# A change to a kernel

A Trainium2 kernel in raw Bass. Each change is traced through the code before it is run; then its result is given, and at the end why.

## The inputs

From the reference program:

~~~python
D_MODEL = 1024
BATCH = 1
SEQ = 256
DEPTH = 4
MEM_LEN = 256
N_MIXERS = 3
MIX_W = 3 * D_MODEL // 4
XATTN_HEADS = 4
XATTN_W = D_MODEL - MIX_W
XATTN_HD = XATTN_W // XATTN_HEADS
DA_HD = 64
DA_HEADS = MIX_W // (2 * DA_HD)
Q_BLOCK = 128
N_BUCKETS = 32
MAX_DISTANCE = 128
HG_DK = 128
HG_HEADS = MIX_W // HG_DK
HG_DV = MIX_W // HG_HEADS
HG_CHUNK = 64
CONV_W = 3
D_FF = ((8 * D_MODEL // 3 + 255) // 256) * 256
LN_EPS = 1e-5
ALPHA = (2 * DEPTH) ** 0.25
BETA = (8 * DEPTH) ** -0.25
N_ATTN = (DEPTH + 2) // 3
N_HGRN = (DEPTH + 1) // 3
N_CONV = DEPTH // 3
ATTN_IN = 3 * MIX_W + XATTN_W
HGRN_IN = 5 * MIX_W + XATTN_W
CONV_IN = 3 * MIX_W + XATTN_W
kernel_name = 'hybrid_diffattn_hgrn2_shortconv_encoder'
_drawn_inputs = setup_inputs
def setup_inputs(seed: int = 0) -> dict:
    key = jax.random.key(seed)
    ks = jax.random.split(key, 18)
    def nrm(k, shape, scale):
        return jax.random.normal(k, shape, jnp.float32) * scale
    return {
        'x': nrm(ks[0], (BATCH, SEQ, D_MODEL), 1.0),
        'mem': nrm(ks[1], (BATCH, MEM_LEN, D_MODEL), 1.0),
        'rel_bias': nrm(ks[2], (N_BUCKETS, DA_HEADS), 0.5),
        'attn_w_in': nrm(ks[3], (N_ATTN, D_MODEL, ATTN_IN), D_MODEL ** -0.5),
        'attn_lambda': nrm(ks[4], (N_ATTN, 4, DA_HD), 0.1),
        'attn_subln': 1.0 + nrm(ks[5], (N_ATTN, 2 * DA_HD), 0.02),
        'hgrn_w_in': nrm(ks[6], (N_HGRN, D_MODEL, HGRN_IN), D_MODEL ** -0.5),
        'hgrn_lower_bound': 1.0 + nrm(ks[7], (DEPTH, 2, MIX_W), 0.1),
        'hgrn_norm': 1.0 + nrm(ks[8], (N_HGRN, MIX_W), 0.02),
        'conv_w_in': nrm(ks[9], (N_CONV, D_MODEL, CONV_IN), D_MODEL ** -0.5),
        'conv_w': nrm(ks[10], (N_CONV, CONV_W, MIX_W), CONV_W ** -0.5),
        'mem_w_kv': nrm(ks[11], (DEPTH, D_MODEL, 2 * XATTN_W), D_MODEL ** -0.5),
        'w_o': nrm(ks[12], (DEPTH, D_MODEL, D_MODEL), BETA * D_MODEL ** -0.5),
        'ln_gain': 1.0 + nrm(ks[13], (DEPTH, 2, D_MODEL), 0.02),
        'ln_bias': nrm(ks[14], (DEPTH, 2, D_MODEL), 0.02),
        'ffn_w_up': nrm(ks[15], (DEPTH, D_MODEL, 2 * D_FF), D_MODEL ** -0.5),
        'ffn_conv': nrm(ks[16], (DEPTH, CONV_W, 2 * D_FF), CONV_W ** -0.5),
        'ffn_w_down': nrm(ks[17], (DEPTH, D_FF, D_MODEL), BETA * D_FF ** -0.5),
    }
def setup_inputs(seed=0):
    import zlib
    import numpy as np
    out = dict(_drawn_inputs(seed))
    spreads = {}
    factors = {'attn_subln': 8.0, 'hgrn_lower_bound': 8.0, 'hgrn_norm': 25.421}
    for name, (base, spread) in spreads.items():
        noise = np.random.default_rng([zlib.crc32(name.encode()), seed]).standard_normal(out[name].shape)
        drawn = base * np.exp(spread * noise) if base else spread * noise
        out[name] = __import__('jax').numpy.asarray(drawn.astype(out[name].dtype))
    for name, factor in factors.items():
        out[name] = (out[name] * factor).astype(out[name].dtype)
    return out
~~~

## The kernel

This version passes the check below. Parts that the changes do not touch are left out, as marked.

~~~python
import math
from contextlib import ExitStack
import numpy as np
import concourse.bass as bass
from concourse import mybir
P = 128
SEQ = 256
D = 1024
KT = D // P
TT = SEQ // P
DEPTH = 4
MIX = 768
HEADS = MIX // P
PAIRS = HEADS // 2
XH = 4
XHD = 64
XW = XH * XHD
HD = 64
NB = 32
MAXD = 128
DFF = 2816
GROUPS = DFF // (2 * P)
UPT = 2 * DFF // P
EPS = 1e-5
ALPHA = (2 * DEPTH) ** 0.25
UNIT = 8 * P
WARM_UP = 2
WARM_X = (2, 2)
WARM_NORM = 6
RAW, SPLIT, AHEAD = 5, 5, 4
LEVELS = 8
ALU = mybir.AluOpType
ACT = mybir.ActivationFunctionType
F32 = mybir.dt.float32
F32R = mybir.dt.float32r
U8 = mybir.dt.uint8
AX = mybir.AxisListType.X
def layer_kind(layer):
    return ("attn", "hgrn", "conv")[layer % 3]
def make_schedule():
    chunks, items = [], []
    rounded = set()
    def round_early(u):
        rounded.add(u)
        items.append(("hi", u))
    def split_units(u):
        items.extend([("lo", u)] if u in rounded else [("hi", u), ("lo", u)])
    late = []
    LATER = {"UA": "taps", "UB": "taps"}
    def chunk(form, role, layer, index, between=(), after=(), held=False):
        c = len(chunks)
        chunks.append((form, role, layer, index))
        levels = role in ("FF", "FB", "HQ", "HV", "HG")
        split_units(2 * c + AHEAD)
        items.append(("half", c, 0))
        if levels:
            round_early(2 * c + 1 + AHEAD)
        items.extend(between)
        items.extend(late)
        late.clear()
        if role in LATER:
            late.append((LATER[role], c))
        if not held and c:
            split_units(2 * c + 1 + AHEAD)
        items.append(("half", c, 1))
        if levels:
            round_early(2 * c + 2 + AHEAD)
        items.extend(after)
    items.append(("turn", "x", 0))
    items.append(("turn", "x", 1))
    for u in range(AHEAD):
        split_units(u)
    norms = 0
    for layer in range(DEPTH):
        kind = layer_kind(layer)
        it = lambda name, *a: (name, layer, *a)
        chunk("F", "XQ", layer, 0)
        if layer == 0:
            items.append(("turn", "mem", 0))
            split_units(1 + AHEAD)
        if kind == "attn":
            order = [("F", "QK", h) for h in range(HEADS)] + [("T", "V", 0), ("T2", "V", 1), ("T2", "V", 2)]
            at = {0: [it("xlog", 0), it("xlog", 1)], 1: [it("xexp", 0)], 2: [it("xexp", 1), it("xprob", 0)],
                  3: [it("xprob", 1)], 5: [it("log", 0), it("log", 1), it("xturn", 0)],
                  6: [it("exp", 0), it("xpv", 0)], 7: [it("exp", 1), it("prob", 0), it("xturn", 1)],
                  8: [it("prob", 1), it("xpv", 1)], 9: [it("turnw", 0), it("log", 2), it("log", 3)],
                  10: [it("exp", 2)], 11: [it("turnw", 1), it("exp", 3), it("prob", 2)],
                  12: [it("prob", 3)], 13: [it("turnw", 2), it("log", 4), it("log", 5), it("pv", 0), it("pv", 1)],
                  14: [it("ms", 0), it("exp", 4)], 15: [it("turnw", 3), it("tok", 0), it("exp", 5), it("prob", 4)],
                  16: [it("scale", 0), it("prob", 5)], 18: [it("turnw", 4), it("pv", 2), it("pv", 3), it("turnw", 5)],
                  19: [it("pv", 4), it("pv", 5), it("ms", 1), it("tok", 1), it("ms", 2)], 20: [it("scale", 1), it("tok", 2)],
                  21: [it("scale", 2)]}
            at[14].append(("seed", 2 * layer, 0))
            at[16].append(("seed", 2 * layer, 1))
            if layer == 0:
                order[1:1] = [("F", "KM", 0), ("T", "VM", 0)]
                at = {h + 4: row for h, row in at.items()}
                at[0], at[1] = [("turn", "mem", 1)], [("bias_rows",)]
                at[5].append(("prepare",))
        elif kind == "conv":
            order = [("F", "CG", 0), ("F", "CG", 1), ("F", "CB", 0), ("F", "CG", 2), ("F", "CG", 3), ("F", "CB", 1),
# ... lines 102 to 132 left out
        for n, (form, role, index) in enumerate(order):
# ... lines 134 to 175 left out
    return chunks, [i for i in items if i[0] not in ("hi", "lo") or i[1] < units]
def trunk_kernel(nc, stream, x, mem, rel_bias, ln, lam, subln, lower, hnorm, cconv, fconv,
                 ident_c, onehot_c, masks_c, out):
    chunks, items = make_schedule()
# ... lines 180 to 187 left out
    for c, (form, role, layer, index) in enumerate(chunks):
# ... lines 189 to 192 left out
    for c, (form, role, layer, index) in enumerate(chunks):
        if role in ("V", "HV"):
# ... lines 195 to 213 left out
    EARLY_TURNS = {(m, 1) for m in range(2 * DEPTH - 1)}
# ... lines 215 to 221 left out
    norm_chunk = {}
# ... lines 223 to 231 left out
        elif name in ("turn", "xturn"):
# ... lines 233 to 236 left out
        elif name in ("turnw", "bias_rows"):
# ... lines 238 to 246 left out
        elif name in ("xpv", "scale", "hpv") or (name == "pv" and item[2] % 2 == 0):
# ... lines 248 to 259 left out
    with ExitStack() as ctx:
        def sb(name, shape, dt=F32):
            return ctx.enter_context(nc.sbuf_tensor(name, shape, dt))
        def sem(name):
            return ctx.enter_context(nc.semaphore(name))
        PAIR = [ctx.enter_context(nc.psum_tensor(f"pair{b}", [P, 2, 512], F32)) for b in range(2)]
        PROJ, SIDE = [t[:, 0, :] for t in PAIR], [t[:, 1, :] for t in PAIR]
        ACC_PAIR = [ctx.enter_context(nc.psum_tensor(f"acc{b}", [P, 2, 512], F32)) for b in range(2)]
        ACC = [t[:, i, :] for t in ACC_PAIR for i in range(2)]
        raw = sb("raw", [P, RAW, UNIT])
        w_hi = sb("w_hi", [P, SPLIT, UNIT], F32R)
        w_lo = sb("w_lo", [P, SPLIT, UNIT], F32R)
# ... lines 272 to 285 left out
        with ExitStack() as place:
            def here(name, shape, dt=F32):
                return place.enter_context(nc.sbuf_tensor(name, shape, dt))
            prob = here("prob", [P, 2, 2, 2, SEQ])
            xprobT = here("xprobT", [P, 2, 2, SEQ])
        with ExitStack() as place:
            gate = here("gate", [P, PAIRS, 512])
            OD = here("od", [P, PAIRS, 2, 2, P])
        kept = sb("kept", [P, 12 * 256])
        with ExitStack() as place:
            y_tok = here("y_tok", [P, TT, D])
            gT_hi = here("gT_hi", [P, 2, 2, SEQ], F32R)
            gT_lo = here("gT_lo", [P, 2, 2, SEQ], F32R)
# ... lines 299 to 310 left out
            here("beside_y", [P, TT, D])
            qk = here("qk", [P, 2, 2, SEQ])
            lg = here("lg", [P, 2, 2, 2, SEQ])
            a_out = here("a_out", [P, PAIRS, 512])
            here("beside_bias", [P, 512 + HEADS * 384])
            probT = here("probT", [P, HEADS, 2, SEQ])
            a_sq = here("a_sq", [P, PAIRS, 512])
        qd = sb("qd", [P, 2, HEADS, SEQ])
        ke = sb("ke", [P, 2, HEADS, SEQ])
        tot = sb("tot", [P, 2, HEADS * SEQ])
        QD, KE, TOT = [[t[:, d] for d in range(2)] for t in (qd, ke, tot)]
        q0 = sb("q0", [P, HEADS, SEQ])
        ksum = sb("ksum", [P, HEADS, SEQ])
        DG = sb("dg", [P, PAIRS, 2, 2, P])
        with ExitStack() as place:
            zeros = here("zeros", [P, 512])
        sig = sb("sig", [P, 2, 512])
        ident = sb("ident", [P, P])
        masks = sb("masks", [P, LEVELS, P], U8)
        fconv_w = sb("fconv_w", [P, DEPTH, 3, UPT])
        stats = sb("stats", [P, TT, 2, 6])
        mean_var = sb("mean_var", [P, TT, 2])
        var_eps = sb("var_eps", [P, TT])
        rstd = sb("rstd", [P, TT])
        minus_half = sb("minus_half", [P, 4])
        ones_col = sb("ones_col", [P, 1])
        cconv_w = sb("cconv_w", [P, 3, HEADS])
        hnorm_w = sb("hnorm_w", [P, HEADS])
        subln_w = sb("subln_w", [P, 2])
        lam_dot = sb("lam_dot", [P, 2, 2])
        lam_exp = sb("lam_exp", [P, 2, 2])
        minus_lam = sb("minus_lam", [P, 2])
        sub_gain = sb("sub_gain", [P, 2])
        lower_w = sb("lower_w", [P, DEPTH, 2 * HEADS])
        lb_max = sb("lb_max", [P, 2 * HEADS])
        lb = sb("lb", [P, 2 * HEADS])
        one_lb = sb("one_lb", [P, 2 * HEADS])
        row_max = sb("row_max", [P, 2, 4])
        neg_max = sb("neg_max", [P, 2, 4])
        row_sum = sb("row_sum", [P, 2, 4])
        row_inv = sb("row_inv", [P, 2, 4])
        ms_sum = sb("ms_sum", [P, PAIRS, 4])
        ms_eps = sb("ms_eps", [P, PAIRS, 4])
        ms_r = sb("ms_r", [P, PAIRS, 4])
        def level_keys(p):
            return ex[:].rearrange("p a b c s -> p (a b c s)")[:, p * 512:(p + 1) * 512]
        def crossed(of, lower, start, count, b):
            other = HEADS * SEQ
            return bass.AP(tensor=of, offset=lower * other + start,
                           ap=[[2 * other, P], [2 * b, count // (2 * b)], [b + (1 - 2 * lower) * other, 2], [1, b]])
        def block_parts(of, p, b, upper, count):
            other = HEADS * SEQ
            return bass.AP(tensor=of, offset=2 * p * SEQ + upper * b,
                           ap=[[2 * other, P], [other + (1 - 2 * upper) * b, 2], [2 * b, SEQ // b],
                               [1 if count else 0, b]])
        def head_out(layer, p):
            return QD[0][:, 2 * p:2 * p + 2, :].rearrange("p h s -> p (h s)") if layer == 1 else a_out[:, p, :]
        def head_sq(layer, p):
            return QD[1][:, 2 * p:2 * p + 2, :].rearrange("p h s -> p (h s)") if layer == 1 else a_sq[:, p, :]
        raw_landed = [sem(f"raw_landed{i}") for i in range(RAW)]
        hi_ready, lo_ready, unit_done = sem("hi_ready"), sem("lo_ready"), sem("unit_done")
        first_hi, first_lo = sem("first_hi"), sem("first_lo")
        acc_done, seeded = sem("acc_done"), sem("seeded")
        x_landed = [sem("x_landed0"), sem("x_landed1a"), sem("x_landed1b")]
        mem_landed, ident_landed = sem("mem_landed"), sem("ident_landed")
        table_landed, small_landed, bias_landed, rows_out = sem("table_landed"), sem("small_landed"), sem("bias_landed"), sem("rows_out")
        gains_landed, out_landed = sem("gains_landed"), sem("out_landed")
        consts_ready = sem("consts_ready")
        turned, turn_hi, turn_lo = sem("turned"), sem("turn_hi"), sem("turn_lo")
        rows_done, rows_ready = sem("rows_done"), sem("rows_ready")
        xq_lower = sem("xq_lower")
        xq_ready, km_ready, vm_ready = sem("xq_ready"), sem("km_ready"), sem("vm_ready")
        qk_ready, v_ready, value_done = sem("qk_ready"), sem("v_ready"), sem("value_done")
        logits_done, max_ready, exp_ready, prob_ready = sem("logits_done"), sem("max_ready"), sem("exp_ready"), sem("prob_ready")
        xprob_ready = sem("xprob_ready")
        prob_turned, probT_ready = sem("prob_turned"), sem("probT_ready")
        xprob_turned, xprobT_ready = sem("xprob_turned"), sem("xprobT_ready")
        pv_done, xpv_done, sq_ready = sem("pv_done"), sem("xpv_done"), sem("sq_ready")
        ms_eps_ready, ms_r_ready, tok_ready = sem("ms_eps_ready"), sem("ms_r_ready"), sem("tok_ready")
        scale_done, scale_hi, scale_read, mix_ready, xmix_ready = sem("scale_done"), sem("scale_hi"), sem("scale_read"), sem("mix_ready"), sem("xmix_ready")
        lower_out, hid_ready, cv_ready, conv_ready, silu_ready, g_ready = sem("lower_out"), sem("hid_ready"), sem("cv_ready"), sem("conv_ready"), sem("silu_ready"), sem("g_ready")
        var_ready, rstd_ready, x_ready = sem("var_ready"), sem("rstd_ready"), sem("x_ready")
        sig_ready, sig_used, off_ready = sem("sig_ready"), sem("sig_used"), sem("off_ready")
# ... lines 394 to 400 left out
        scratch = nc.dram_tensor("bias_scratch", [HEADS, 512], F32, kind="Internal").ap()
        out_dram = out.rearrange("b (t p) d -> p (b t) d", p=P)
        x_dram = x.rearrange("b (t p) d -> p (b t) d", p=P)
        mem_dram = mem.rearrange("b (t p) d -> p (b t) d", p=P)
        small = [(onehot, onehot_c), (table, rel_bias), (masks_in, masks_c), (fconv_w, fconv),
                 (cconv_w, cconv), (hnorm_w, hnorm), (subln_w, subln), (lower_w, lower)]
        SMALL = 16 * (len(small) - 2 + 1)
        def first_of(layer, roles):
            return next(c for c, ch in enumerate(chunks) if ch[2] == layer and ch[1] in roles)
        load_gains = {}
        for layer in range(DEPTH):
            load_gains[first_of(layer, ("XQ",)) + 8] = 2 * layer
            load_gains[first_of(layer, ("UA",)) + 8] = 2 * layer + 1
        def act_of(form, role, layer, index):
            if role in ("KM", "VM"):
                return [lambda k, s: memT_hi[:, k, s], lambda k, s: memT_lo[:, k, s]]
            if role == "WO":
                return [lambda k, s: mixT_hi[:, 2 * index[1] + k, s], lambda k, s: mixT_lo[:, 2 * index[1] + k, s]]
            if role == "DN":
                g = index[1] % 2
                return [lambda k, s: gT_hi[:, g, k, s], lambda k, s: gT_lo[:, g, k, s]]
            return [lambda k, s: xT_hi[:, k, s], lambda k, s: xT_lo[:, k, s]]
        def norms_before(layer, role):
            return 2 * layer + (1 if role in ("UA", "UB") else 0)
        def proj_read(n):
            c = proj_chunk[n]
            form, role, layer, index = chunks[c]
            u = role_ord[c]
            return {"XQ": lambda: (xq_ready, u + 1), "KM": lambda: (km_ready, u + 1), "VM": lambda: (vm_ready, u + 1),
                    "QK": lambda: (qk_ready, u + 1), "V": lambda: (v_ready, value_ord[layer, index] + 1),
                    "HV": lambda: (v_ready, value_ord[layer, index] + 1),
                    "UA": lambda: (hid_ready, 2 * u + 1), "UB": lambda: (hid_ready, 2 * u + 2),
                    "FF": lambda: (sig_ready, sig_ord[c] + 1), "FB": lambda: (sig_ready, sig_ord[c] + 1),
                    "HQ": lambda: (sig_used, sig_ord[c] + 1), "HG": lambda: (sig_used, sig_ord[c] + 1),
                    "CG": lambda: (prod_ready, u + 1), "CB": lambda: (gb_read, u + 1)}[role]()
        def values_of(layer, p):
            return value_ord[layer, 0 if p == 0 else 2] + 1
        def logits_read(n):
            return (exp_ready if logit_name[n] == "xlog" else max_ready), n + 1
# ... lines 440 to 456 left out
        def scale_hi_count(layer, p):
            return sum(1 for i in items if i[0] == "scale" and layer_kind(i[1]) == "attn" and i[1:] <= (layer, p))
        def x_count(m, t, h):
            return 2 * (TT * m + t) + h + 1
        def side_bank(pos, k=0):
            return SIDE[side_ord[pos, k][0]]
        def turn_bank(pos, b):
            return ACC[b] if items[pos][1:3] in EARLY_TURNS else side_bank(pos, b)
        def turn_parts(item):
            return range(2) if len(item) == 3 else item[3:]
        block = ctx.enter_context(nc.Block())
        @block.sync
        def _(sp):
            sp.dma_start(x_tok[:, 0], x_dram[:, 0]).then_inc(x_landed[0], 16)
            sp.dma_start(ident[:], ident_c).then_inc(ident_landed, 16)
            for h in range(2):
                at = slice(h * 512, (h + 1) * 512)
                sp.dma_start(x_tok[:, 1, at], x_dram[:, 1, at]).then_inc(x_landed[1 + h], 16)
            def load_unit(u):
                sp.dma_start(raw[:, u % RAW, :], stream[u // 2, :, (u % 2) * UNIT:(u % 2 + 1) * UNIT]).then_inc(
                    raw_landed[u % RAW], 16)
            for u in range(4):
                load_unit(u)
            for dst, src in small[:2]:
                sp.dma_start(dst[:], src).then_inc(table_landed, 16)
            load_unit(4)
            sp.dma_start(y_tok[:], mem_dram).then_inc(mem_landed, 16)
            def load_small(n):
                if n < len(small):
                    dst, src = small[n]
                    sp.dma_start(dst[:], src).then_inc(small_landed, 16)
                elif n == len(small):
                    sp.dma_start(lam_w[:], bass.AP(tensor=lam.tensor, offset=0, ap=[[0, P], [1, 2 * 4 * HD]])).then_inc(
                        small_landed, 16)
            def load_bias():
                sp.dma_start(bias[:], bass.AP(tensor=scratch.tensor, offset=1,
                                              ap=[[1, P], [512, HEADS], [1, 384]])).then_inc(bias_landed, 16)
            for u in range(RAW, 2 * nchunks):
                c = u // 2
                sp.wait_ge(lo_ready, u - RAW + 1)
                load_unit(u)
                load_small(2 + u - RAW)
                if u % 2 == 0 and c in load_gains:
                    m = load_gains[c]
                    if m >= 1:
                        sp.wait_ge(x_ready, x_count(m - 1, 1, 1))
                    sp.dma_start(gains[:], bass.AP(tensor=ln.tensor, offset=m * 2 * D,
                                                   ap=[[0, P], [1, 2 * D]])).then_inc(gains_landed, 16)
                if u == RAW + 6:
                    sp.wait_ge(rows_ready, 1)
                    sp.dma_start(scratch, bias_rows[:]).then_inc(rows_out, 16)
                if u == RAW + 8:
                    sp.wait_ge(rows_out, 16)
                    load_bias()
                if u == 2 * first_of(2, ("CG",)) + 16:
                    sp.wait_ge(x_ready, x_count(3, 1, 1))
                    load_bias()
            for t in range(TT):
                for h in range(2):
                    at = slice(h * 512, (h + 1) * 512)
                    sp.wait_ge(x_ready, x_count(2 * DEPTH - 1, t, h))
                    sp.dma_start(out_dram[:, t, at], x_tok[:, t, at]).then_inc(out_landed, 16)
            sp.wait_ge(out_landed, 16 * 2 * TT)
        @block.tensor
        def _(pe):
            def side(pos, k=0):
                b, n = side_ord[pos, k]
                if n:
                    pe.wait_ge(*side_read(b, n - 1))
                return SIDE[b]
            def logits_banks(pos):
                n = logit_ord[pos]
                if n >= 2:
                    pe.wait_ge(*logits_read(n - 2))
                return ACC[2 * (n % 2)], ACC[2 * (n % 2) + 1]
            def half(c, i, pos, begun=False):
                form, role, layer, index = chunks[c]
                a_hi, a_lo = act_of(*chunks[c])
                chunks_of_sum = 4 if role == "WO" else GROUPS
                final = form == "O" and index[0] == chunks_of_sum - 1
                held = form == "O" and index[0] == chunks_of_sum - 2
                if c == 0:
                    pe.wait_ge(*(hi_ready, 2) if i else (first_hi, 1))
                else:
                    pe.wait_ge(lo_ready, 2 * c + (2 if final or c in early else i + 1))
# ... lines 542 to 564 left out
                if role in ("UA", "UB") and (begun or c in early):
# ... lines 566 to 578 left out
                    if not begun:
                        if i == 0:
                            last.then_inc(unit_done, 2)
                        return
                elif role in ("UA", "UB") or c in conv_wide | xq_wide:
# ... lines 584 to 601 left out
                elif c == 0:
                    bank, every = PROJ[0][:, i * SEQ:(i + 1) * SEQ], slice(0, SEQ)
                    for k4 in (0, KT // 2):
# ... lines 605 to 611 left out
                        if k4 == 0:
                            pe.wait_ge(*(lo_ready, 2) if i else (first_lo, 1))
                        elif i == 0:
                            pe.wait_ge(lo_ready, 1)
# ... lines 616 to 618 left out
                elif form == "F":
# ... lines 620 to 622 left out
                    for k in range(first, end):
                        at = slice(k * P, (k + 1) * P)
                        if i == 0 and k == KT // 2 and role != "KM":
                            pe.wait_ge(turn_lo, xT_turned)
                        pe.matmul(bank, w_hi[:, slot, at], a_hi(k, every), start=(k == 0), stop=False)
                        pe.matmul(bank, w_hi[:, slot, at], a_lo(k, every), start=False, stop=False)
                        last = pe.matmul(bank, w_lo[:, slot, at], a_hi(k, every), start=False, stop=(k == KT - 1))
                elif form == "T2":
                    for t in range(TT):
                        n, tok = proj_ord[c] - (index - 1) + t, slice(t * P, (t + 1) * P)
                        if (index, i, t) == (1, 0, 1):
                            pe.wait_ge(*proj_read(n - 2))
                        for j in range(2):
                            k, at = 4 * (index - 1) + 2 * i + j, slice(j * 512, (j + 1) * 512)
                            pe.matmul(PROJ[n % 2], a_hi(k, tok), w_hi[:, slot, at], start=(k == 0), stop=False)
                            pe.matmul(PROJ[n % 2], a_hi(k, tok), w_lo[:, slot, at], start=False, stop=False)
                            last = pe.matmul(PROJ[n % 2], a_lo(k, tok), w_hi[:, slot, at], start=False, stop=(k == KT - 1))
                        if (index, i, t) == (2, 1, 0):
                            last.then_inc(value_done, 1)
                elif form == "T":
                    bank = PROJ[proj_ord[c] % 2]
                    for t in [0] if begun else [1] if i == 1 and c in parted else [0, 1]:
                        dst, tok = bank[:, t * 256:(t + 1) * 256], slice(t * P, (t + 1) * P)
                        for j in range(4):
                            k, at = 4 * i + j, slice(j * 256, (j + 1) * 256)
                            end = i == 1 and j == 3
                            pe.matmul(dst, a_hi(k, tok), w_hi[:, slot, at], start=(i == 0 and t == 0 and j == 0),
                                      stop=False, skip_group_check=True)
                            pe.matmul(dst, a_hi(k, tok), w_lo[:, slot, at], start=False, stop=False,
                                      skip_group_check=True)
                            last = pe.matmul(dst, a_lo(k, tok), w_hi[:, slot, at], start=False, stop=end,
                                             skip_group_check=True)
                else:
                    def add(c, ks, t, h):
                        b_hi, b_lo = act_of(*chunks[c])
                        n, tok, dst, at = chunks[c][3][0], slice(t * P, (t + 1) * P), ACC[2 * t + h][:], slice(h * 512, h * 512 + 512)
                        for k in ks:
                            slot = (2 * c + k) % SPLIT
                            end = n == chunks_of_sum - 1 and k == 1
                            pe.matmul(dst, b_hi(k, tok), w_hi[:, slot, at], start=False, stop=False, skip_group_check=True)
                            pe.matmul(dst, b_hi(k, tok), w_lo[:, slot, at], start=False, stop=False, skip_group_check=True)
                            last = pe.matmul(dst, b_lo(k, tok), w_hi[:, slot, at], start=False, stop=end, skip_group_check=True)
                        return last
                    if final and i == 0:
                        add(c, (0, 1), 0, 0).then_inc(acc_done, 1)
                        add(c, (0, 1), 0, 1).then_inc(acc_done, 1)
                        return
                    if final:
                        for k in range(2):
                            add(c - 1, (k,), 1, 0)
                            add(c - 1, (k,), 1, 1).then_inc(unit_done, 1)
                        add(c, (0, 1), 1, 0).then_inc(acc_done, 1)
                        add(c, (0, 1), 1, 1).then_inc(unit_done, 2)
                        return
                    for t in ([0] if held else [0, 1]):
                        tok = slice(t * P, (t + 1) * P)
                        for b, w in ((a_hi, w_hi), (a_hi, w_lo), (a_lo, w_hi)):
                            for h in range(2):
                                last = pe.matmul(ACC[2 * t + h][:], b(i, tok), w[:, slot, h * 512:h * 512 + 512],
                                                 start=False, stop=False, skip_group_check=True)
                    if held:
                        return
                if not begun:
                    last.then_inc(unit_done, 1)
            def idle_work(count):
                for _ in range(count):
                    pe.matmul(ACC[0][:], zeros[:, 0:P], zeros[:], start=True, stop=True)
            pe.wait_ge(consts_ready, 3)
            idle_work(WARM_UP)
            for pos, item in enumerate(items):
                name = item[0]
                if name == "half":
                    last_half = item[1]
                    half(item[1], item[2], pos)
                elif name == "warm":
                    n = proj_ord[last_half + 1]
                    pe.wait_ge(*proj_read(n - 2))
                    for _ in range(WARM_NORM):
                        pe.matmul(PROJ[n % 2], mixT_hi[:, 0, 0:P], mixT_hi[:, 0:2, :].rearrange("p a s -> p (a s)"),
                                  start=True, stop=True)
                elif name == "part":
                    half(item[1], 1, pos, begun=True)
                elif name == "early":
                    if item[2] == 0:
                        side(pos)
                    half(item[1], item[2], pos, begun=True)
                elif name == "turn":
                    what, t = item[1:3]
                    if what in ("x", "mem"):
                        pe.wait_ge(ident_landed, 16)
                        pe.wait_ge(x_landed[t] if what == "x" else mem_landed, 16)
                        src = x_tok if what == "x" else y_tok
                    else:
                        src = x_tok
                    for b in turn_parts(item):
# ... lines 718 to 724 left out
                        for k in range(4):
                            last = pe.matmul(bank[:, k * P:(k + 1) * P], src[:, t, (4 * b + k) * P:(4 * b + k + 1) * P],
                                             ident[:], start=(k == 0), stop=True, is_transpose=True, skip_group_check=True)
                        last.then_inc(turned, 1)
                    if what == "x":
                        idle_work(WARM_X[t])
                elif name == "bias_rows":
                    bank = side(pos, 0)
                    pe.wait_ge(table_landed, 32)
                    pe.matmul(bank[0:HEADS, :], table[:], onehot[:], start=True, stop=True).then_inc(rows_done, 1)
                elif name == "xlog":
                    layer, pr = item[1:]
# ... lines 737 to 847 left out
        def _(act):
            def round_unit(u):
                act.wait_ge(raw_landed[u % RAW], 16 * (u // RAW + 1))
                if u >= SPLIT:
                    act.wait_ge(unit_done, u - SPLIT + 1)
                if u == 0:
                    nc.scalar.activation(w_hi[:, 0, 0:512], raw[:, 0, 0:512], ACT.Copy).then_inc(first_hi, 1)
                    nc.scalar.activation(w_hi[:, 0, 512:UNIT], raw[:, 0, 512:UNIT], ACT.Copy).then_inc(hi_ready, 1)
                    return
                nc.scalar.activation(w_hi[:, u % SPLIT, :], raw[:, u % RAW, :], ACT.Copy).then_inc(hi_ready, 1)
            def post(c):
                form, role, layer, index = chunks[c]
# ... lines 860 to 863 left out
                if form == "T2":
                    if index == 2:
                        at = slice(256, MIX)
                        act.wait_ge(value_done, sum(ch[0] == "T2" for ch in chunks[:c + 1]) // 2)
                        nc.scalar.activation(v_tok[:, 0, at], PROJ[(n - 1) % 2][:], ACT.Copy).then_inc(v_ready, 1)
                        act.wait_ge(unit_done, 2 * c + 2)
                        nc.scalar.activation(v_tok[:, 1, at], bank[:], ACT.Copy).then_inc(v_ready, 1)
                    return
                if role != "CB" or c in conv_wide:
                    act.wait_ge(unit_done, 2 * c + 2)
                if c in xq_wide:
                    nc.scalar.activation(xq[:], PAIR[n % 2][:, :, SEQ:512], ACT.Copy, scale=XHD ** -0.5).then_inc(xq_lower, 1)
# ... lines 876 to 1049 left out
        def _(dve):
            v = nc.vector
            steps = [0]
            def link(ins):
                steps[0] += 1
                ins.then_inc(dve_step, 1)
                dve.wait_ge(dve_step, steps[0])
            def lo_unit(u):
                if u == 0:
                    dve.wait_ge(first_hi, 1)
                    v.tensor_tensor(w_lo[:, 0, 0:512], raw[:, 0, 0:512], w_hi[:, 0, 0:512].bitcast(F32),
                                    ALU.subtract).then_inc(first_lo, 1)
                    dve.wait_ge(hi_ready, 1)
                    v.tensor_tensor(w_lo[:, 0, 512:UNIT], raw[:, 0, 512:UNIT], w_hi[:, 0, 512:UNIT].bitcast(F32),
# ... lines 1064 to 1066 left out
                if u >= SPLIT:
                    dve.wait_ge(unit_done, u - SPLIT + 1)
                v.tensor_tensor(w_lo[:, u % SPLIT, :], raw[:, u % RAW, :], w_hi[:, u % SPLIT, :].bitcast(F32),
                                ALU.subtract).then_inc(lo_ready, 1)
            def split(hi, lo, src, done):
                link(v.tensor_copy(hi, src))
                v.tensor_tensor(lo, src, hi.bitcast(F32), ALU.subtract).then_inc(done, 1)
            def taps(dst, src, weights):
                for i in range(len(dst)):
                    last = v.scalar_tensor_tensor(dst[i][:, 1:SEQ], src[i][:, 0:SEQ - 1], weights(0, i),
                                                  dst[i][:, 1:SEQ], ALU.mult, ALU.add)
                link(last)
                for i in range(len(dst)):
                    last = v.scalar_tensor_tensor(dst[i][:, 0:SEQ - 1], src[i][:, 1:SEQ], weights(2, i),
                                                  dst[i][:, 0:SEQ - 1], ALU.mult, ALU.add)
                return last
            def two(ap):
                return ap.rearrange("p (a s) -> p a s", a=2)
            def post(c):
# ... lines 1086 to 1109 left out
                elif role == "CB":
                    dve.wait_ge(unit_done, 2 * c + 2)
                    dve.wait_ge(mix_ready, PAIRS * layer + index)
                    if c in conv_wide:
# ... lines 1114 to 1121 left out
            def first_queries(c):
                p, bank = chunks[c][3], PROJ[proj_ord[c] % 2]
                dve.wait_ge(sig_ready, sig_ord[c] + 1)
                v.scalar_tensor_tensor(q0[:, 2 * p:2 * p + 2, :], two(bank[:]), P ** -0.5, two(sig[:, 0, :]), ALU.mult,
                                       ALU.mult).then_inc(sig_used, 1)
            def outgate(c):
                dve.wait_ge(sig_ready, sig_ord[c] + 1)
                v.tensor_tensor(gate[:, chunks[c][3], :], PROJ[proj_ord[c] % 2][:], sig[:, 0, :], ALU.mult).then_inc(sig_used, 1)
            def key_sums(layer, p):
                mine = slice(2 * p, 2 * p + 2)
                dve.wait_ge(sig_used, sig_ord[first_of(layer, ("FF",)) + 3 * p + 1] + 1)
                v.tensor_tensor(ksum[:, mine, :], KE[0][:, mine, :], KE[1][:, mine, :], ALU.add).then_inc(fw_ready[p], 1)
            def queries(layer, p, d):
                mine = slice(2 * p, 2 * p + 2)
                dve.wait_ge(sig_used, sig_ord[first_of(layer, ("FF",)) + 3 * p + 2] + 1)
                v.tensor_tensor(QD[d][:, mine, :], q0[:, mine, :], two(TOT[d][:, 512 * p:512 * p + 512]), ALU.mult).then_inc(
                    fw_ready[p], 1)
            def outer_taps(c):
# ... lines 1140 to 1146 left out
                if w == 1:
# ... lines 1148 to 1152 left out
                    if index >= 2:
                        dve.wait_ge(unit_done, 2 * down_chunk[layer, index - 2] + 2)
                    split(gT_hi[:, index % 2], gT_lo[:, index % 2], gated[:], g_ready)
            def grow_blocks(p, n):
                b = 2 ** (n - 1)
                def parts(of, upper, count):
                    return block_parts(of, p, b, upper, count)
                dve.wait_ge(fw_ready[p], 3 * n)
                v.tensor_tensor(parts(ke, 0, b), parts(ke, 0, b), parts(tot, 1, 0), ALU.mult).then_inc(fw_ready[p], 1)
                v.tensor_tensor(parts(qd, 1, b), parts(qd, 1, b), parts(tot, 0, 0), ALU.mult).then_inc(fw_ready[p], 1)
                dve.wait_ge(fw_ready[p], 3 * n + 2)
                whole = bass.AP(tensor=tot, offset=2 * p * SEQ, ap=[[2 * HEADS * SEQ, P], [HEADS * SEQ, 2], [2 * b, SEQ // b]])
                lower = bass.AP(tensor=tot, offset=2 * p * SEQ + b, ap=[[2 * HEADS * SEQ, P], [HEADS * SEQ, 2], [2 * b, SEQ // b]])
                v.tensor_tensor(whole, whole, lower, ALU.mult).then_inc(fw_ready[p], 1)
            def prepare():
# ... lines 1168 to 1173 left out
                last.then_inc(lam_dots, 1)
                link(v.tensor_tensor(lb_max[:], lower_w[:, 0, :], lower_w[:, 1, :], ALU.max))
                for k in range(2, DEPTH):
                    link(v.tensor_tensor(lb_max[:], lb_max[:], lower_w[:, k, :], ALU.max))
                for k in range(DEPTH):
                    last = v.tensor_tensor(lower_w[:, k, :], lower_w[:, k, :], lb_max[:], ALU.subtract)
                last.then_inc(lb_diff, 1)
                dve.wait_ge(lam_exps, 1)
                for j, layer in enumerate(k for k in range(DEPTH) if layer_kind(k) == "attn"):
                    lam_init = 0.8 - 0.6 * math.exp(-0.3 * layer)
                    v.scalar_tensor_tensor(minus_lam[:, j:j + 1], lam_exp[:, j, 1:2], -lam_init, lam_exp[:, j, 0:1],
                                           ALU.add, ALU.subtract)
                    link(v.tensor_scalar(sub_gain[:, j:j + 1], subln_w[:, j:j + 1], 1.0 - lam_init, None, ALU.mult))
                dve.wait_ge(lb_exp, 1)
                link(v.tensor_tensor(one_lb[:], lower_w[:, 0, :], lower_w[:, 2, :], ALU.add))
                link(v.tensor_tensor(one_lb[:], one_lb[:], lower_w[:, 3, :], ALU.add))
                link(v.tensor_tensor(lb_max[:], one_lb[:], lower_w[:, 1, :], ALU.add))
                link(v.reciprocal(lb_max[:], lb_max[:]))
                v.tensor_tensor(lb[:], lower_w[:, 1, :], lb_max[:], ALU.mult)
                link(v.tensor_tensor(one_lb[:], one_lb[:], lb_max[:], ALU.mult))
            v.memset(ones_col[:], 1.0).then_inc(consts_ready, 1)
            v.memset(minus_half[:], -0.5).then_inc(consts_ready, 1)
            v.memset(zeros[:], 0.0).then_inc(consts_ready, 1)
            for pos, item in enumerate(items):
# ... lines 1198 to 1204 left out
                elif name == "q0":
                    first_queries(item[1])
                elif name == "sums":
                    key_sums(*item[1:])
                elif name == "queries":
                    queries(*item[1:])
                elif name == "outgate":
                    outgate(item[1])
                elif name == "prepare":
                    prepare()
                elif name == "turn":
                    what, t = item[1:3]
                    n = turn_ord[what, t]
                    hi, lo = (memT_hi, memT_lo) if what == "mem" else (xT_hi, xT_lo)
                    for b in turn_parts(item):
                        at = (slice(None), slice(4 * b, 4 * b + 4), slice(t * P, (t + 1) * P))
                        dve.wait_ge(turn_hi, 2 * n + b + 1)
                        v.tensor_tensor(lo[at], turn_bank(pos, b)[:].rearrange("p (k s) -> p k s", k=4),
                                        hi[at].bitcast(F32), ALU.subtract).then_inc(turn_lo, 1)
                elif name == "stats":
                    m, t = item[1], item[2]
                    for h in range(2):
                        if (t, h) == (1, 1):
                            dve.wait_ge(unit_done, 2 * norm_chunk[m] + 2)
                        else:
                            dve.wait_ge(acc_done, 3 * m + 2 * t + h + 1)
                        last = v.bn_stats(stats[:, t, h, :], ACC[2 * t + h][:])
                    link(last)
                    link(v.bn_aggr(mean_var[:, t, :], stats[:, t].rearrange("p a b -> p (a b)")))
                    v.tensor_scalar(var_eps[:, t:t + 1], mean_var[:, t, 1:2], EPS, None, ALU.add).then_inc(var_ready, 1)
                elif name == "norm":
                    m, t = item[1], item[2]
                    dve.wait_ge(gains_landed, 16 * (m + 1))
                    def centre(h):
                        at = slice(h * 512, (h + 1) * 512)
                        link(v.scalar_tensor_tensor(y_tok[:, t, at], ACC[2 * t + h][:], mean_var[:, t, 0:1], gains[:, 0, at],
                                                    ALU.subtract, ALU.mult))
                    def scale(h):
                        at = slice(h * 512, (h + 1) * 512)
                        v.scalar_tensor_tensor(x_tok[:, t, at], y_tok[:, t, at], rstd[:, t:t + 1], gains[:, 1, at],
                                               ALU.mult, ALU.add).then_inc(x_ready, 1)
                    centre(0)
                    dve.wait_ge(rstd_ready, TT * m + t + 1)
                    scale(0)
                    centre(1)
                    scale(1)
                elif name in ("xlog", "log"):
                    n = logit_ord[pos]
                    s = n % 2
                    dve.wait_ge(logits_done, n + 1)
                    if name == "xlog":
                        for i in range(2):
                            last = v.tensor_reduce(row_max[:, s, 2 * i:2 * i + 2], two(ACC[2 * s + i][:]), AX, ALU.max)
                    else:
                        if n == head_logit[0] or n == head_logit[HEADS]:
                            dve.wait_ge(bias_landed, 16 if n == head_logit[0] else 32)
                        for i in range(2):
                            for t in range(TT):
                                j, at = 2 * i + t, (1 - t) * P
                                last = v.tensor_tensor_reduce(
                                    lg[:, s, i, t, :], ACC[2 * s + i][:, t * SEQ:(t + 1) * SEQ],
                                    bass.AP(tensor=bias, offset=item[2] * 384 + 383 - at, ap=[[HEADS * 384, P], [-1, SEQ]]), 1.0, -3.0e38, ALU.add, ALU.max, row_max[:, s, j:j + 1])
                    link(last)
                    v.tensor_scalar(neg_max[:, s, :], row_max[:, s, :], -1.0, None, ALU.mult).then_inc(max_ready, 1)
                elif name in ("xprob", "prob"):
# ... lines 1270 to 1278 left out
                    if name == "xprob":
                        link(v.reciprocal(row_inv[:, s, :], row_sum[:, s, :]))
                        v.tensor_tensor(prob[:, s].rearrange("p i t s -> p (i t) s"),
                                        ex[:, s].rearrange("p i t s -> p (i t) s"),
                                        row_inv[:, s, :].rearrange("p (j one) -> p j one", one=1).broadcast_to([P, 4, SEQ]),
                                        ALU.mult).then_inc(xprob_ready, 1)
                    else:
                        link(v.reciprocal(row_inv[:, s, :], row_sum[:, s, :]))
                        lj = 0 if item[1] == 0 else 1
                        v.tensor_scalar(row_inv[:, s, 2:4], row_inv[:, s, 2:4], minus_lam[:, lj:lj + 1], None, ALU.mult)
# ... lines 1289 to 1332 left out
                elif name == "level":
# ... lines 1334 to 1337 left out
                    if n < LEVELS:
                        dst, src = DG[:, p].rearrange("p i k s -> p (i k s)"), side_bank(pos)[:]
                        if n == 0:
                            v.tensor_copy(dst, src).then_inc(level_read[p], 1)
                        else:
                            dve.wait_ge(level_read[p], n)
# ... lines 1344 to 1347 left out
        def _(pool):
            steps = [0]
            def link(ins):
                steps[0] += 1
                ins.then_inc(pool_step, 1)
                pool.wait_ge(pool_step, steps[0])
# ... lines 1354 to 1367 left out
    chunks, _ = make_schedule()
    stream = np.empty((len(chunks), P, 2 * UNIT), np.float32)
    def tiles(w, cols):
        for i, col in enumerate(cols):
            yield i, w[:, col:col + P].reshape(KT, P, P).transpose(1, 0, 2).reshape(P, KT * P)
    for c, (form, role, layer, index) in enumerate(chunks):
# ... lines 1374 to 1411 left out
    return np.eye(P, dtype=np.float32), onehot, masks
def kernel(**inputs):
# ... lines 1414 to 1431 left out
    args = {k[3:]: nc.dram_tensor(k, v.shape, mybir.dt.from_np(v.dtype), kind="ExternalInput").ap()
            for k, v in arrays.items()}
    out = nc.dram_tensor("out_0", (1, SEQ, D), F32, kind="ExternalOutput").ap()
# ... lines 1435 to 1438 left out
~~~

## The check

Each version is built for the chip and then run in the instruction-level simulator with its race detector on. The run must end, and the outputs must be finite and agree with the reference within bounds. A version can fail by a data race, a semaphore race, a deadlock, NaN or inf, wrong values, a read of memory that it has not written, or a refusal by the build. The simulator fills memory that was never written with NaN and refuses most reads of bytes that still belong to an earlier tile.

## Change 1, to the kernel above

~~~diff
--- before.py
+++ after.py
@@ -51,7 +51,8 @@
         c = len(chunks)
         chunks.append((form, role, layer, index))
         levels = role in ("FF", "FB", "HQ", "HV", "HG")
-        split_units(2 * c + AHEAD)
+        if c:
+            split_units(2 * c + AHEAD)
         items.append(("half", c, 0))
         if levels:
             round_early(2 * c + 1 + AHEAD)
@@ -77,6 +78,7 @@
         chunk("F", "XQ", layer, 0)
         if layer == 0:
             items.append(("turn", "mem", 0))
+            split_units(AHEAD)
             split_units(1 + AHEAD)
         if kind == "attn":
             order = [("F", "QK", h) for h in range(HEADS)] + [("T", "V", 0), ("T2", "V", 1), ("T2", "V", 2)]
@@ -329,6 +331,7 @@
         masks = sb("masks", [P, LEVELS, P], U8)
         fconv_w = sb("fconv_w", [P, DEPTH, 3, UPT])
         stats = sb("stats", [P, TT, 2, 6])
+        last_stats = sb("last_stats", [P, 4, 6])
         mean_var = sb("mean_var", [P, TT, 2])
         var_eps = sb("var_eps", [P, TT])
         rstd = sb("rstd", [P, TT])
@@ -369,7 +372,7 @@
             return QD[1][:, 2 * p:2 * p + 2, :].rearrange("p h s -> p (h s)") if layer == 1 else a_sq[:, p, :]
         raw_landed = [sem(f"raw_landed{i}") for i in range(RAW)]
         hi_ready, lo_ready, unit_done = sem("hi_ready"), sem("lo_ready"), sem("unit_done")
-        first_hi, first_lo = sem("first_hi"), sem("first_lo")
+        first_hi, first_lo, last_done = sem("first_hi"), sem("first_lo"), sem("last_done")
         acc_done, seeded = sem("acc_done"), sem("seeded")
         x_landed = [sem("x_landed0"), sem("x_landed1a"), sem("x_landed1b")]
         mem_landed, ident_landed = sem("mem_landed"), sem("ident_landed")
@@ -477,10 +480,10 @@
                     raw_landed[u % RAW], 16)
             for u in range(4):
                 load_unit(u)
+            sp.dma_start(y_tok[:], mem_dram).then_inc(mem_landed, 16)
             for dst, src in small[:2]:
                 sp.dma_start(dst[:], src).then_inc(table_landed, 16)
             load_unit(4)
-            sp.dma_start(y_tok[:], mem_dram).then_inc(mem_landed, 16)
             def load_small(n):
                 if n < len(small):
                     dst, src = small[n]
@@ -672,6 +675,16 @@
                             add(c - 1, (k,), 1, 0)
                             add(c - 1, (k,), 1, 1).then_inc(unit_done, 1)
                         add(c, (0, 1), 1, 0).then_inc(acc_done, 1)
+                        if layer == DEPTH - 1 and role == "DN":
+                            b_hi, b_lo = act_of(*chunks[c])
+                            for q in range(2):
+                                dst, at = ACC[3][:, q * 256:(q + 1) * 256], slice(512 + q * 256, 768 + q * 256)
+                                for k in (0, 1):
+                                    for b, w in ((b_hi, w_hi), (b_hi, w_lo), (b_lo, w_hi)):
+                                        last = pe.matmul(dst, b(k, slice(P, SEQ)), w[:, (2 * c + k) % SPLIT, at], start=False,
+                                                         stop=(k == 1 and b is b_lo), skip_group_check=True)
+                                last.then_inc(last_done, 1)
+                            return
                         add(c, (0, 1), 1, 1).then_inc(unit_done, 2)
                         return
                     for t in ([0] if held else [0, 1]):
@@ -1223,14 +1236,24 @@
                                         hi[at].bitcast(F32), ALU.subtract).then_inc(turn_lo, 1)
                 elif name == "stats":
                     m, t = item[1], item[2]
-                    for h in range(2):
-                        if (t, h) == (1, 1):
-                            dve.wait_ge(unit_done, 2 * norm_chunk[m] + 2)
-                        else:
-                            dve.wait_ge(acc_done, 3 * m + 2 * t + h + 1)
-                        last = v.bn_stats(stats[:, t, h, :], ACC[2 * t + h][:])
-                    link(last)
-                    link(v.bn_aggr(mean_var[:, t, :], stats[:, t].rearrange("p a b -> p (a b)")))
+                    if (m, t) == (2 * DEPTH - 1, 1):
+                        for q in range(4):
+                            if q == 0:
+                                dve.wait_ge(acc_done, 3 * m + 3)
+                            elif q >= 2:
+                                dve.wait_ge(last_done, q - 1)
+                            last = v.bn_stats(last_stats[:, q, :], ACC[2 + q // 2][:, q % 2 * 256:(q % 2 + 1) * 256])
+                        link(last)
+                        link(v.bn_aggr(mean_var[:, t, :], last_stats[:].rearrange("p a b -> p (a b)")))
+                    else:
+                        for h in range(2):
+                            if (t, h) == (1, 1):
+                                dve.wait_ge(unit_done, 2 * norm_chunk[m] + 2)
+                            else:
+                                dve.wait_ge(acc_done, 3 * m + 2 * t + h + 1)
+                            last = v.bn_stats(stats[:, t, h, :], ACC[2 * t + h][:])
+                        link(last)
+                        link(v.bn_aggr(mean_var[:, t, :], stats[:, t].rearrange("p a b -> p (a b)")))
                     v.tensor_scalar(var_eps[:, t:t + 1], mean_var[:, t, 1:2], EPS, None, ALU.add).then_inc(var_ready, 1)
                 elif name == "norm":
                     m, t = item[1], item[2]
~~~

### Trace

**1. Hunks in the diff's order.**
- `chunk`: `split_units(2 * c + AHEAD)` is skipped for c = 0, so unit 4 leaves its old place. Touches items `hi`/`lo` 4.
- Layer loop: `split_units(AHEAD)` goes after `("turn", "mem", 0)`, before unit 5.
- `last_stats`, SBUF [128, 4, 6] F32, is new: 96 bytes per partition.
- `last_done` is a new semaphore.
- SP: the load of `mem` into `y_tok` moves ahead of `small[:2]` and `load_unit(4)`.
- PE, final DN chunk of layer 3, second half: the sum into `ACC[3]` is cut into two column halves, each incrementing `last_done`. The `unit_done` +2 is dropped there.
- DVE `stats`, (m, t) = (7, 1): four `bn_stats` of 256 columns into `last_stats`. The other branch is the old code, indented.

**2. Does moving unit 4 change the counts or starve anyone?**
Old items: units 0..3, unit 4, half (0,0), half (0,1), turn mem 0, unit 5. New: units 0..3, half (0,0), half (0,1), turn mem 0, unit 4, unit 5. Units still run in ascending order, so the nth `lo_ready` still belongs to unit n-1. Chunk 0 waits for `first_hi` 1, `first_lo` 1, `lo_ready` 1, `hi_ready` 2 and `lo_ready` 2, all from units 0 and 1. Chunk 1 waits for `lo_ready` 3 and 4, from units 2 and 3. Chunk 2 half 0 waits for 5, which unit 4 supplies. Unit 4 has u < SPLIT, so its round waits for `raw_landed[4]` only.

ACT and DVE now meet turn mem 0 before unit 4. That turn needs PE's transpose, which waits on `ident_landed`, `mem_landed` and the side bank. `side_read` is left out, but no unit-4 value enters the printed waits. SP issues `load_unit(5)` after `lo_ready` 1, which unit 0 gives. No cycle appears.

**3. Does the earlier `mem` DMA meet a user of `y_tok`?**
SP waits on nothing between its old and new place, and the DMAs there carry their own semaphores: `mem_landed`, `table_landed`, `raw_landed[4]`. The printed users wait on those semaphores, so no ordering that they need is lost. The first printed reader is PE's turn, after `mem_landed` 16. The first printed writer after it is `centre`, in the norms much later. The addresses of `onehot` and `table` are left out, but the swap gives no new pair of concurrent accesses.

**4. Does the split final sum cover exactly the old one?**
Old: `add(c, (0, 1), 1, 1)`, with dst `ACC[3]`, tok 128:256, weight columns 512:1024, k = 0 and 1, three products each. New, q = 0: dst columns 0:256, weights 512:768. For q = 1: dst 256:512, weights 768:1024. Each q runs k = 0, 1 with (hi, hi), (hi, lo), (lo, hi), slot `(2 * c + k) % SPLIT`, and `start=False`. Six matmuls per half and twelve in all give the same products. `b is b_lo` compares objects from one `act_of` call, so stop falls on the sixth. The preceding `add(c - 1, (k,), 1, 1)` covered the whole bank. The values are complete.

**5. Does anybody still wait for the lost `unit_done` +2?**
Let the chunks number n; the last is n-1. The old stats wait was `unit_done`, `2 * norm_chunk[m] + 2`, and for m = 7, t = 1 it is replaced. Slot reuse asks at most for u = 2n-1: `u - SPLIT + 1` = 2n-5. The two `.then_inc(unit_done, 1)` of `add(c - 1, ...)` still run, bringing the count to 2n-2, which suffices. The `gT` wait names `down_chunk[layer, index - 2]`, never the last. Part of ACT's `post` is left out, so its treatment of form O cannot be read. No printed line waits for 2n.

**6. Are DVE's new waits and operands right?**
m = 7: `acc_done` must reach 24. The old formula for t = 1, h = 0 is 3·7 + 2 + 0 + 1 = 24, the same. q = 0 and 1 read `ACC[2]` columns 0:256 and 256:512. q = 2 waits for `last_done` 1 and reads `ACC[3]` 0:256; q = 3 waits for `last_done` 2 and reads 256:512. All four write their own row of `last_stats` before `link(last)`, and `bn_aggr` reads 24 values per partition from equal counts. The norm's `centre(1)` on `ACC[3]` follows q = 3 on the same engine, after PE's last increment. Each stats operand has one PSUM input in fp32 and an SBUF output, which the PSUM access table permits.

**7. May DVE read half of `ACC[3]` while PE writes the other half?**
`ACC_PAIR` is [P, 2, 512] F32, so each `t[:, i, :]` is 512 × 4 = 2048 bytes: one whole PSUM bank. Both halves of `ACC[3]` are in one bank, on all 128 partitions.

PE issues the six q = 0 matmuls, the sixth carrying `last.then_inc(last_done, 1)`, then the six q = 1 matmuls into `dst` = `ACC[3][:, 256:512]`. PE has no wait between them. DVE's q = 2 needs only `last_done` 1, then runs `bn_stats` on `ACC[3][:, 0:256]`. Nothing orders that read against the q = 1 writes: `last_done` 2 is awaited only before q = 3.

The bytes are disjoint. The Trainium skill's PSUM page settles that: a TensorE write and a VectorE read in the same bank and quadrant at once raise `PSUM_COLLISION`, whether the columns overlap or not, and readers mostly get wrong data. It says to guard by bank, not by address.

**8. Can the schedule keep them apart by luck?**
After `acc_done` 24, PE has six q = 0 matmuls and DVE two 256-element `bn_stats`. Either DVE is waiting when `last_done` turns 1, and reads as PE starts q = 1, or it arrives somewhat later, still with six q = 1 matmuls in which to meet them. Separation would need DVE late by the whole q = 1 block. No semaphore enforces that.

The old code avoided this: stats for (1, 1) waited until both columns of the bank were finished. The printed `acc_done` increments of the final sum likewise hand over one whole bank at a time.

**9. Remaining places.**
`last_stats` adds 96 bytes; the total cannot be formed with the placements left out. Its four rows are all written before `bn_aggr`. `last_done` has a single incrementer, PE, and starts at zero. The old `stats` branch keeps its counts for m < 7 and for (7, 0).

**10. Weighing.**
The moved unit and DMA, the dropped increment and the sums close on printed lines. One fault remains: `bn_stats` at q = 2 reads the bank that PE is still filling at q = 1, unordered. It should be met at the last norm as a PSUM bank conflict, a data race. The doubt is whether the check counts disjoint columns of one bank; if it went by bytes alone, the values would agree and the version would pass.

Verdict before the run: it fails with a data race (chance of passing: 27 in 100).

### Result

The version failed with a data race.

~~~text
PsumBankConflict: PSUM bank conflict (core 0): DVE READ(acc1) and the earlier PE WRITE(acc1) both use PSUM bank 7, partitions 0-31, and nothing orders them: the earlier instruction is PE instruction #7195 and engine DVE is only synchronized with PE instructions through #7189.
Prior Instruction I-9398 :  PE Matmult out=[dt.float32@acc1_set+768:[[1024, 128], [1, 256]]] in=[dt.float32r@w_hi_set+3840:[[5120, 128], [1, 256]], dt.float32r@gT_lo_set+384:[[1024, 128], [1, 128]]] start_tensor_calc=False stop_tensor_calc=True tile_size=(128, 128) tile_position=(0, 0)  update:S[last_done]++1
Current Instruction I-15342 : DVE BNStats wait:S[last_done]>=1 out=[dt.float32@last_stats_set+12:[[24, 128], [1, 6]]] in=[dt.float32@acc1_set+512:[[1024, 128], [1, 256]]] 
~~~

## Trying a fix

Step 7 found it: DVE's q = 2 read at `acc1` offset 512, synchronized only through PE #7189, meets PE's q = 1 write #7195 at offset 768, both in bank 7. DVE must wait for `last_done` 2 before any `ACC[3]` read.

~~~diff
--- before.py
+++ after.py
@@ -1241,6 +1241,6 @@
                             if q == 0:
                                 dve.wait_ge(acc_done, 3 * m + 3)
-                            elif q >= 2:
-                                dve.wait_ge(last_done, q - 1)
+                            elif q == 2:
+                                dve.wait_ge(last_done, 2)
                             last = v.bn_stats(last_stats[:, q, :], ACC[2 + q // 2][:, q % 2 * 256:(q % 2 + 1) * 256])
                         link(last)
~~~

PE increments `last_done` exactly twice, the second time on its last matmul into `ACC[3]`, so both `bn_stats` of that bank and `centre(1)` now follow every write there. The wait needs nothing from DVE, so no cycle arises, and both increments are counted. The reads of `ACC[2]` still run beside PE's writes to the other bank. The risk left is a reader of the dropped `unit_done` +2 in left-out lines, or a fault after the last stats; both look unlikely. Chance of passing: 93 in 100.

The patched version passed the check.

The run confirms the wait on `last_done` 2 as a cure in the simulator; the patched version was not run on a chip. It gives up the overlap of the q = 2 `bn_stats` with PE's q = 1 matmuls, so the first `last_done` increment now releases nothing by itself. The early reads of `ACC[2]`, the moved unit and the moved `mem` load stay.

## Why change 1 failed

Two engines may not use one PSUM bank and quadrant at once, even at disjoint columns. The rule comes from the Trainium skill's PSUM page, and the order has to cover every access to that bank and quadrant, not only the columns read. Before the change, `dve.wait_ge(unit_done, 2 * norm_chunk[m] + 2)` followed the bank's last matmul.

A chip is exposed too: by that page an overlap raises `PSUM_COLLISION` and readers mostly get wrong data. Not run.

The trace in hindsight. Step 7 decided it, and the result settles step 10's doubt: the check does count disjoint columns of one bank.

Step 5's "No printed line waits for 2n" was not closed by the printed code: `act.wait_ge(unit_done, 2 * c + 2)` in ACT's `post` gives 2n for the last chunk unless left-out lines keep that chunk away from it. The patched version still drops the `unit_done` +2 and ran to its end, so no wait that was executed needed it. Its 2n-5 and 2n-2 recount correctly.

Step 2 left `side_read` open; the patched version keeps the moved unit and the moved `mem` load, and passed with both.

To carry over. When a PSUM result is handed to VectorE in pieces, check that every TensorE write to the bank and quadrant being read is ordered before or after the read, because disjoint columns of one bank and quadrant still conflict.
